# A change to a kernel

A Trainium2 kernel in Tile for eight cores. Each change is traced through the code before it is run; then its result is given, and at the end why.

## The inputs

From the reference program:

~~~python
D_MODEL = 1024
BATCH = 1
SEQ = 512
DEPTH = 1
SB_HEADS = 8
SB_HEAD_DIM = 64
SB_WIDTH = SB_HEADS * SB_HEAD_DIM
SB_BLOCK = 128
POOL_WINDOWS = (2, 4, 8, 16)
POOL_GROUPS = 4
POOL_GROUP_DIM = 64
POOL_WIDTH = POOL_GROUPS * POOL_GROUP_DIM
GM_GROUPS = 4
GM_GROUP_DIM = 64
GM_WIDTH = GM_GROUPS * GM_GROUP_DIM
GM_CHUNK = 128
N_BRANCH = 3
D_FF = 4 * D_MODEL
RMS_EPS = 1e-6
IN_SIZES = (SB_WIDTH, SB_WIDTH, SB_WIDTH, POOL_WIDTH, GM_WIDTH, GM_WIDTH, N_BRANCH * D_MODEL)
D_IN = sum(IN_SIZES)
IN_SPLITS = tuple(int(s) for s in np.cumsum(IN_SIZES)[:-1])
kernel_name = "hybrid_stickbreak_pool_gmlp_block"
_drawn_inputs = setup_float32
def setup_float32(seed: int = 0) -> dict:
    key = jax.random.key(0)
    ks = jax.random.split(key, 18)
    def nrm(k, shape, scale):
        return jax.random.normal(k, shape, jnp.float32) * scale
    def gain(k, shape):
        return 1.0 + 0.05 * jax.random.normal(k, shape, jnp.float32)
    return {
        "x": nrm(ks[0], (BATCH, SEQ, D_MODEL), 1.0),
        "w_in": nrm(ks[1], (DEPTH, D_MODEL, D_IN), D_MODEL ** -0.5),
        "w_pool": nrm(ks[2], (DEPTH, POOL_GROUPS, POOL_GROUP_DIM, POOL_GROUP_DIM), POOL_GROUP_DIM ** -0.5),
        "pool_scale": gain(ks[3], (DEPTH, POOL_WIDTH)),
        "gm_gain": gain(ks[4], (DEPTH, GM_WIDTH)),
        "w_spatial": nrm(ks[5], (DEPTH, GM_GROUPS, GM_CHUNK, GM_CHUNK), GM_CHUNK ** -0.5),
        "b_spatial": gain(ks[6], (DEPTH, GM_GROUPS, GM_CHUNK)),
        "w_br_sb": nrm(ks[7], (DEPTH, SB_WIDTH, D_MODEL), SB_WIDTH ** -0.5),
        "w_br_pool": nrm(ks[8], (DEPTH, POOL_WIDTH, D_MODEL), POOL_WIDTH ** -0.5),
        "w_br_gm": nrm(ks[9], (DEPTH, GM_WIDTH, D_MODEL), GM_WIDTH ** -0.5),
        "w_out": nrm(ks[10], (DEPTH, D_MODEL, D_MODEL), D_MODEL ** -0.5),
        "g_mix_pre": gain(ks[11], (DEPTH, D_MODEL)),
        "g_mix_post": gain(ks[12], (DEPTH, D_MODEL)),
        "g_ff_pre": gain(ks[13], (DEPTH, D_MODEL)),
        "g_ff_post": gain(ks[14], (DEPTH, D_MODEL)),
        "w_ff_in": nrm(ks[15], (DEPTH, D_MODEL, D_FF), D_MODEL ** -0.5),
        "w_ff_out": nrm(ks[16], (DEPTH, D_FF, D_MODEL), D_FF ** -0.5),
    }
def setup_float32(seed=0):
    import zlib
    import numpy as np
    out = dict(_drawn_inputs(seed))
    spreads = {}
    factors = {'gm_gain': 4.758, 'b_spatial': 3.078}
    for name, (base, spread) in spreads.items():
        noise = np.random.default_rng([zlib.crc32(name.encode()), seed]).standard_normal(out[name].shape)
        drawn = base * np.exp(spread * noise) if base else spread * noise
        out[name] = __import__('jax').numpy.asarray(drawn.astype(out[name].dtype))
    for name, factor in factors.items():
        out[name] = (out[name] * factor).astype(out[name].dtype)
    return out
def setup_inputs():
    return {k: jnp.asarray(v).astype(jnp.bfloat16) for k, v in setup_float32(0).items()}
~~~

## The kernel

This version passes the check below.

~~~python
import numpy as np
import ml_dtypes
from concourse import mybir, bass
from concourse import replica_groups as rg
BF = mybir.dt.bfloat16
F32 = mybir.dt.float32
AF = mybir.ActivationFunctionType
OP = mybir.AluOpType
ET = mybir.EngineType
GROUPS = [list(range(8))]
EPS = 1e-6
S8 = ("core_a", "core_b", "hbm")
LNSET = "natural_log_exp_and_others"
GESET = "gelu_apprx_tanh_and_others"
def input_shard_spec():
    return {
        "x": (None, S8, None),
        "w_spatial": (None, None, "hbm", None),
        "b_spatial": (None, None, "hbm"),
        "w_br_sb": (None, None, S8),
        "w_br_pool": (None, None, S8),
        "w_br_gm": (None, None, S8),
        "w_out": (None, S8, None),
        "w_ff_in": (None, None, S8),
        "w_ff_out": (None, S8, None),
    }
def pool_bands():
    b = np.zeros((2, 80, 4, 64), np.float32)
    for v in range(2):
        for g in range(4):
            w = 2 ** (g + 1)
            for t in range(64):
                n = min(t + 1, w) if v == 0 else w
                b[v, t + 17 - w:t + 17, g, t] = 1.0 / n
                b[v, t + 16, g, t] -= 1.0
    return b.astype(ml_dtypes.bfloat16)
def kernel(tc, ins, outs):
    nc = tc.nc
    with tc.sbuf_pool(name="sb", bufs=1) as sb, tc.psum_pool(name="ps", bufs=1) as pp:
        with tc.manual_schedule(engines={ET.PE, ET.Activation, ET.DVE, ET.SP}):
            body(tc, nc, ins, outs[0], sb, pp)
def body(tc, nc, ins, out, sb, pp):
    V, A, G, T, SP = nc.vector, nc.scalar, nc.gpsimd, nc.tensor, nc.sync
    def bank(i, shape, dt=F32):
        return pp.tile(shape, dt, tag=f"b{i}", name=f"b{i}")
    def st(shape, dt, name):
        return sb.tile(shape, dt, name=name)
    def mm(out, lhsT, rhs, start, stop):
        return T.matmul(out, lhsT, rhs, start=start, stop=stop, skip_group_check=True)
    def after(load, dep):
        tc.add_manual_dep(load.ins, dep.ins.name, mybir.DependencyInfo(mybir.DependencyClass.Sync, mybir.DependencyReason.DATA), reason="order")
    def gather(dst, src, pat, stream, **kw):
        with tc.collective(replica_groups=GROUPS, shared_outs=[dst], sems=1, stream=stream) as cc:
            inc = cc.remote_dma_broadcast_einops(dst, src, remote_sem=cc.sems[0], **pat, **kw)
            cc.wait_inc(cc.sems[0], inc, acquire=[dst])
        return cc.last_trigger
    gr1 = st([8, 128], BF, "gr1")
    A.dma_start(out=gr1[:], in_=ins["g_mix_pre"][0].rearrange("(k p) -> k p", p=128))
    A.preload_act_table_set(LNSET)
    xs = st([64, 1024], BF, "xs")
    SP.dma_start(out=xs[:], in_=ins["x"][0])
    wr = ins["w_in"][0].rearrange("(k p) n -> p k n", p=128)
    wqk = st([128, 8, 128], BF, "wqk")
    wv = st([128, 8, 64], BF, "wv")
    wuv = st([128, 8, 512], BF, "wuv")
    SP.dma_start(out=wuv[:, 0:4], in_=wr[:, 0:4, 1792:2304])
    SP.dma_start(out=wuv[:, 4:8], in_=wr[:, 4:8, 1792:2304])
    pid = nc.partition_id()
    SP.dma_start(out=wqk[:, :, 0:64], in_=wr[:, :, bass.ds(pid * 64, 64)])
    SP.dma_start(out=wqk[:, :, 64:128], in_=wr[:, :, bass.ds(pid * 64 + 512, 64)])
    gr = st([20, 128], BF, "gr")
    for i, nm in enumerate(("g_mix_post", "g_ff_pre")):
        SP.dma_start(out=gr[8 * i:8 * i + 8], in_=ins[nm][0].rearrange("(k p) -> k p", p=128))
    for i, nm in enumerate(("pool_scale", "gm_gain")):
        SP.dma_start(out=gr[16 + 2 * i:18 + 2 * i], in_=ins[nm][0].rearrange("(k p) -> k p", p=128))
    wsp = st([64, 4, 128], BF, "wsp")
    bd = st([128, 2, 128], BF, "bd")
    bb = st([128, 2, 64], BF, "bb")
    ident = st([128, 128], BF, "ident")
    dum = st([128, 512], BF, "dum")
    V.memset(dum[:], 0.0)
    pdum = bank(4, [128, 512])
    def dummies(n, b=None):
        p = pdum if b is None else bank(b, [128, 512])
        for i in range(n):
            mm(p[:], dum[:, 0:128], dum[:], True, True)
    G.memset(ident[:], 0.0)
    G.affine_select(out=ident[:], in_=ident[:], compare_op=OP.not_equal, fill=1.0, base=0, pattern=[[-1, 128]], channel_multiplier=1)
    epst = st([128, 1], F32, "epst")
    V.memset(epst[:], 4 * EPS)
    negm = st([128, 128], BF, "negm")
    G.memset(negm[:], 0.0)
    G.affine_select(out=negm[:], in_=negm[:], compare_op=OP.is_gt, fill=-1e30, base=0, pattern=[[1, 128]], channel_multiplier=-1)
    negu = st([128, 128], BF, "negu")
    G.memset(negu[:], -1.0)
    G.affine_select(out=negu[:], in_=negu[:], compare_op=OP.is_ge, fill=0.0, base=0, pattern=[[-1, 128]], channel_multiplier=1)
    causal = st([64, 192], BF, "causal")
    G.memset(causal[:], 1.0)
    G.affine_select(out=causal[:], in_=causal[:], compare_op=OP.is_ge, fill=0.0, base=-64, pattern=[[1, 192]], channel_multiplier=-1)
    nones = st([128, 128], BF, "nones")
    V.memset(nones[:], -1.0)
    ones = st([128, 128], BF, "ones")
    V.memset(ones[:], 1.0)
    hT = st([128, 8, 528], BF, "hT")
    V.memset(hT[:, :, 0:16], 0.0)
    qT = st([128, 512], BF, "qT")
    kT = st([128, 512], BF, "kT")
    vz = st([128, 4, 128], BF, "vz")
    ss2 = st([64, 2], F32, "ss2")
    scr = st([64, 1024], BF, "scr")
    A.activation(scr[:, 0:512], xs[:, 0:512], AF.Square, accum_out=ss2[:, 0:1])
    V.scalar_tensor_tensor(out=scr[:, 512:1024], in0=xs[:, 512:1024], scalar=1.0 / 1024, in1=xs[:, 512:1024], op0=OP.mult, op1=OP.mult, accum_out=ss2[:, 1:2])
    pg1 = bank(1, [128, 8], BF)
    dummies(3)
    T.transpose(pg1[:], gr1[:], ident[0:8, 0:8])
    g1 = st([128, 8], F32, "g1")
    V.tensor_scalar(out=ss2[:, 1:2], in0=ss2[:, 1:2], scalar1=EPS, scalar2=None, op0=OP.add)
    eps1 = st([64, 1], F32, "eps1")
    V.memset(eps1[:], EPS)
    rsx = st([64, 1], F32, "rsx")
    A.activation(rsx[:], ss2[:, 0:1], AF.Ln, bias=ss2[:, 1:2], scale=1.0 / 1024)
    A.activation(rsx[:], rsx[:], AF.Exp, scale=-0.5)
    A.preload_act_table_set(GESET)
    pw = bank(6, [64, 2, 4, 64], BF)
    V.tensor_copy(g1[:], pg1[:])
    dg = st([64, 64], BF, "dg")
    V.tensor_scalar(out=dg[:], in0=ident[0:64, 0:64], scalar1=rsx[:], scalar2=None, op0=OP.mult)
    px = [bank(b, [128, 4, 64]) for b in (0, 7)]
    for k in range(8):
        mm(px[k // 4][:, k % 4], xs[:, 128 * k:128 * k + 128], dg[:], True, True)
    dummies(1)
    hsr = st([128, 8, 64], BF, "hsr")
    for c in range(4):
        s = slice(2 * c, 2 * c + 2)
        ev1 = V.tensor_tensor(hsr[:, s], px[c // 2][:, 2 * (c % 2):2 * (c % 2) + 2], g1[:, s].unsqueeze(2).to_broadcast([128, 2, 64]), OP.mult)
        trig = gather(hT[:, s, 16:528], hsr[:, s], dict(repeat="R p k f -> S p k (R f)"), f"h{c}")
    ev = st([128, 2, 8, 256], BF, "ev")
    V.memset(qT[64:128], 0.0)
    V.memset(kT[64:128], 0.0)
    V.memset(bd[:], 0.0)
    V.memset(vz[:], 0.0)
    wp = st([128, 8, 256], BF, "wp")
    after(SP.dma_start(out=wv[:], in_=wr[:, :, bass.ds(pid * 64 + 1024, 64)]), ev1)
    SP.dma_start(out=wsp[:], in_=ins["w_spatial"][0].rearrange("g t p -> t g p"))
    SP.dma_start(out=wp[:], in_=wr[:, :, 1536:1792])
    for h in range(2):
        SP.dma_start(out=bb[64 * h:64 * h + 64],
                     in_=ins["b_spatial"][0].rearrange("(t h) s -> h t s", h=2)[h].partition_broadcast(64))
        SP.dma_start(out=bd[64 * h:64 * h + 64, :, 64 * h:64 * h + 64],
                     in_=ins["w_pool"][0].rearrange("(t h) c d -> h c t d", h=2)[h])
    pband = st([80, 4, 64], BF, "pband")
    bands = nc.inline_tensor(pool_bands())
    SP.dma_start(out=pband[:], in_=bands[bass.ds((pid + 7) // 8, 1)].rearrange("v s g t -> s (v g) t"))
    wg = st([128, 3, 8, 128], BF, "wg")
    hp = st([128, 8, 80], BF, "hp")
    with tc.issue_after(trig.ins):
        G.tensor_copy(hp[:, :, 16:80], hsr[:])
    puv = bank(2, [128, 128 + 256])
    pu, pvv = puv[:, 0:128], puv[0:64, 128:384]
    mm(pu[:, 0:64], wuv[:, 0, 0:128], hsr[:, 0], True, False)
    for k in range(8):
        mm(pvv, hsr[:, k], wuv[:, k, 256:512], False, k == 7)
    for k in range(8):
        for t in range(2):
            if k or t:
                mm(pu[:, 64 * t:64 * t + 64], wuv[:, k, 128 * t:128 * t + 128], hsr[:, k], False, k == 7)
    pgv = bank(5, [128, 20], BF)
    T.transpose(pgv[:], gr[:], ident[0:20, 0:20])
    pxo = bank(1, [128, 8, 64], BF)
    for k in range(8):
        T.transpose(pxo[:, k], xs[:, 128 * k:128 * k + 128], ident[0:64, 0:64])
    gu = st([128, 128], F32, "gu")
    gvv = st([64, 256], F32, "gvv")
    A.activation(gvv[:], pvv, AF.Gelu_apprx_tanh)
    A.activation(gu[:], pu, AF.Gelu_apprx_tanh)
    A.preload_act_table_set(LNSET)
    sv = st([64, 1], F32, "sv")
    scv = st([64, 256], F32, "scv")
    V.scalar_tensor_tensor(out=scv[:], in0=gvv[:], scalar=1.0, in1=gvv[:], op0=OP.mult, op1=OP.mult, accum_out=sv[:])
    rsv = st([64, 1], F32, "rsv")
    A.activation(rsv[:], sv[:], AF.Ln, bias=eps1[:], scale=1.0 / 256)
    A.activation(rsv[:], rsv[:], AF.Exp, scale=-0.5)
    pq = [bank(7, [128, 256]), bank(0, [128, 256])]
    order = [(k, i) for k in range(6) for i in (1, 0)] + [(6, 1), (7, 1), (6, 0), (7, 0)]
    for k, i in order:
        mm(pq[i][:], wqk[:, k], hT[:, k, 16 + 256 * i:272 + 256 * i], k == 0, k == 7)
    A.activation(qT[0:64, 256:512], pq[1][0:64], AF.Copy, scale=0.125)
    V.tensor_copy(kT[0:64, 256:512], pq[1][64:128])
    A.activation(qT[0:64, 0:256], pq[0][0:64], AF.Copy, scale=0.125)
    kev = V.tensor_copy(kT[0:64, 0:256], pq[0][64:128])
    vn = st([64, 256], BF, "vn")
    vop = V.tensor_scalar(out=vn[:], in0=gvv[:], scalar1=rsv[:], scalar2=None, op0=OP.mult)
    vall = st([64, 8, 256], BF, "vall")
    gather(vall[:], vn[:], dict(repeat="R p f -> S p R f"), "vn")
    V.tensor_copy(hp[:, :, 0:16], hT[:, :, bass.ds(pid * 64, 16)])
    vch = st([64, 2, 256], BF, "vch")
    after(SP.dma_start(out=wg[:, 2], in_=wr[:, :, bass.ds(pid * 128 + 2304 + 2048, 128)]), vop)
    gvec = st([128, 20], F32, "gvec")
    V.tensor_copy(gvec[:], pgv[:])
    gpost, g2, psc, gmgain = gvec[:, 0:8], gvec[:, 8:16], gvec[:, 16:18], gvec[:, 18:20]
    xo = st([128, 8, 64], BF, "xo")
    V.tensor_copy(xo[:], pxo[:])
    gpg2 = st([128, 8], F32, "gpg2")
    V.tensor_tensor(gpg2[:], gpost, g2, OP.mult)
    xg2 = st([128, 8, 64], F32, "xg2")
    G.tensor_tensor(xg2[:], xo[:], g2.unsqueeze(2).to_broadcast([128, 8, 64]), OP.mult)
    G.tensor_copy(vch[:], vall[:, bass.ds((pid // 2) * 2, 2)])
    units = {0: [(2, 256, 512, 0), (3, 384, 512, 256)],
             1: [(1, 256, 512, 0), (0, 256, 512, 256)],
             2: [(0, 0, 256, 0), (1, 128, 256, 256)]}
    width = {0: 384, 1: 512, 2: 384}
    z = {}
    E = st([128, 3, 512], F32, "E")
    L = st([128, 3, 512], BF, "L")
    at = st([128, 3, 512], BF, "at")
    for b in range(3):
        z[b] = bank(3 + b, [128, width[b]])
        first = True
        for (j, t0, t1, o) in units[b]:
            mm(z[b][:, o:o + t1 - t0], kT[:, 128 * j:128 * j + 128], qT[:, t0:t1], first, False)
            first = False
            if t0 <= 128 * j < t1:
                oo = o + 128 * j - t0
                mm(z[b][:, oo:oo + 128], ident[:], negm[:], False, False)
    def softplus(b):
        w = width[b]
        A.activation(E[:, b, 0:w], z[b][:], AF.Exp)
        A.activation(E[:, b, 0:w], E[:, b, 0:w], AF.Ln, bias=1.0)
        return V.scalar_tensor_tensor(out=L[:, b, 0:w], in0=E[:, b, 0:w], scalar=44.0, in1=z[b][:], op0=OP.min, op1=OP.max)
    def prob(b):
        A.activation(at[:, b, 0:width[b]], z[b][:], AF.Exp)
    wvp = bank(1, [128, 4, 64])
    for n in range(4):
        for k in range(8):
            mm(wvp[:, n], hT[:, k, 16 + 128 * n:144 + 128 * n], wv[:, k], n == 0 and k == 0, k == 7)
    wst = st([64, 2, 4, 64], BF, "wst")
    softplus(0)
    V.tensor_copy(vz[:, :, 0:64], wvp[:])
    after(SP.dma_start(out=wg[:, 0], in_=wr[:, :, bass.ds(pid * 128 + 2304, 128)]), kev)
    SP.dma_start(out=wg[:, 1], in_=wr[:, :, bass.ds(pid * 128 + 2304 + 1024, 128)])
    mm(z[0][:, 256:384], negu[:], L[:, 0, 256:384], False, True)
    mm(z[0][:, 128:256], nones[:], L[:, 0, 256:384], False, False)
    mm(z[0][:, 0:256], negu[:], L[:, 0, 0:256], False, True)
    for m in range(2):
        for g in range(4):
            T.transpose(pw[:, m, g], wsp[:, g, 64 * m:64 * m + 64], ident[0:64, 0:64])
    softplus(1)
    for m in range(2):
        V.tensor_tensor(wst[:, m], pw[:, m], causal[:, bass.ds((pid % 2) * 64 + 64 - 64 * m, 64)].unsqueeze(1).to_broadcast([64, 4, 64]), OP.mult)
    softplus(2)
    prob(0)
    ppl = bank(0, [80, 256])
    def pproj(k0, k1):
        for k in range(k0, k1):
            mm(ppl[:], hp[:, k], wp[:, k], k == 0, k == 7)
    pproj(0, 4)
    for (o, own) in ((0, False), (256, True)):
        mm(z[1][:, o + 128:o + 256], nones[:], L[:, 0, 256:384], False, False)
        mm(z[1][:, o:o + 256], nones[:], L[:, 0, 0:256], False, False)
        if own:
            mm(z[1][:, o:o + 256], nones[:], L[:, 1, 0:256], False, False)
        mm(z[1][:, o:o + 256], negu[:], L[:, 1, o:o + 256], False, True)
    prob(1)
    pproj(4, 8)
    pmx = bank(2, [128, 2, 64])
    for g in range(4):
        q = slice(64 * (g % 2), 64 * (g % 2) + 64)
        for m in range(2):
            mm(pmx[q, g // 2], vch[:, m, 64 * g:64 * g + 64], wst[:, m, g], g < 2 and m == 0, m == 1)
    gm_ = st([128, 2, 64], F32, "gm_")
    gmt = st([128, 2, 64], BF, "gmt")
    V.tensor_tensor(gm_[:], pmx[:], gmgain.unsqueeze(2).to_broadcast([128, 2, 64]), OP.mult)
    V.tensor_tensor(gm_[:], gm_[:], bb[:], OP.add)
    V.tensor_tensor(gmt[:].rearrange("p t f -> p (t f)"), gm_[:].rearrange("p t f -> p (t f)"), gu[:], OP.mult)
    opg = st([128, 4, 512], BF, "opg")
    gather(opg[:, 2:4], gmt[:], dict(repeat="R p t f -> S p t (R f)"), "gm")
    P = st([80, 256], BF, "P")
    pmb = st([128, 2, 64], BF, "pmb")
    mm(z[2][:, 256:384], negu[:], L[:, 2, 256:384], False, True)
    mm(z[2][:, 128:256], nones[:], L[:, 2, 256:384], False, False)
    mm(z[2][:, 0:256], negu[:], L[:, 2, 0:256], False, True)
    prob(2)
    A.preload_act_table_set(GESET)
    def halves(ap):
        return ap.rearrange("p k (r h f) -> p k h r f", h=2, f=32)
    hTv = halves(hT[:, :, 16:528])
    th = st([128, 2, 3, 256], BF, "th")
    sg = st([128, 3, 256], F32, "sg")
    mg = st([128, 2, 3, 256], BF, "mg")
    mT = st([128, 2, 256], BF, "mT")
    pg, br = {}, {}
    def gate(hf, b, bk, ks=(0, 8)):
        if ks[0] == 0:
            pg[hf, b] = bank(bk, [128, 8, 32])
        for k in range(*ks):
            mm(pg[hf, b][:], wg[:, b, k], hTv[:, k, hf], k == 0, k == 7)
        if ks[1] == 8:
            p = pg[hf, b][:].rearrange("p r f -> p (r f)")
            if hf == 0:
                A.activation(th[:, hf, b], p, AF.Tanh, scale=0.5)
            else:
                A.activation(sg[:, b], p, AF.Exp, scale=-1.0)
    def sigmoid(b, part=None):
        if part != 1:
            A.activation(sg[:, b], sg[:, b], AF.Ln, bias=1.0)
        if part != 0:
            A.activation(th[:, 1, b], sg[:, b], AF.Exp, scale=-1.0)
    po = bank(1, [128, 512])
    oT = st([64, 512], BF, "oT")
    osb = st([128, 4, 512], BF, "osb")
    pat_o = dict(repeat="R (p c) f -> S (R p) c f", sizes={"c": 4})
    mm(po[:, 256:512], vz[:, 2], at[:, 0, 0:256], True, False)
    mm(po[:, 384:512], vz[:, 3], at[:, 0, 256:384], False, False)
    mm(po[:, 256:512], vz[:, 1], at[:, 1, 0:256], False, False)
    mm(po[:, 256:512], vz[:, 0], at[:, 1, 256:512], False, True)
    oev0 = V.tensor_copy(oT[:, 256:512], po[0:64, 256:512])
    V.tensor_copy(P[:], ppl[:])
    gather(osb[:, :, 256:512], oT[:, 256:512], pat_o, "oa")
    gate(0, 2, 6, (0, 4))
    mm(po[:, 0:256], vz[:, 0], at[:, 2, 0:256], False, False)
    mm(po[:, 128:256], vz[:, 1], at[:, 2, 256:384], False, True)
    oev = V.tensor_copy(oT[:, 0:256], po[0:64, 0:256])
    gather(osb[:, :, 0:256], oT[:, 0:256], pat_o, "ob")
    pwin = bank(2, [128, 2, 64])
    for g in range(4):
        mm(pwin[64 * (g % 2):64 * (g % 2) + 64, g // 2], P[:, 64 * g:64 * g + 64], pband[:, g], g < 2, True)
    V.tensor_copy(pmb[:], pwin[:])
    gate(0, 2, 6, (4, 8))
    pl = bank(2, [128, 2, 64])
    for t in range(2):
        mm(pl[:, t], bd[:, t], pmb[:, t], t == 0, True)
    plm = st([128, 2, 64], BF, "plm")
    ple = V.tensor_tensor(plm[:], pl[:], psc.unsqueeze(2).to_broadcast([128, 2, 64]), OP.mult)
    gather(opg[:, 0:2], plm[:], dict(repeat="R p t f -> S p t (R f)"), "pl")
    wbs = st([128, 4, 128], BF, "wbs")
    wbp = st([128, 4, 128], BF, "wbp")
    wo = st([128, 1024], BF, "wo")
    gfb = st([128, 256], BF, "gfb")
    SP.dma_start(out=wbp[:, 2:4], in_=ins["w_br_gm"][0].rearrange("(t p) n -> p t n", p=128))
    after(SP.dma_start(out=wbs[:], in_=ins["w_br_sb"][0].rearrange("(P c) n -> P c n", c=4)), oev0)
    after(SP.dma_start(out=wbp[:, 0:2], in_=ins["w_br_pool"][0].rearrange("(t p) n -> p t n", p=128)), oev)
    SP.dma_start(out=wo[:], in_=ins["w_out"][0])
    gfsrc = ins["g_ff_post"][0].rearrange("(q c) -> q c", q=4)
    SP.dma_start(out=gfb[:], in_=gfsrc.partition_broadcast(32))
    w1 = st([128, 8, 512], BF, "w1")
    w2 = st([128, 4, 1024], BF, "w2")
    w1r = ins["w_ff_in"][0].rearrange("(k p) n -> p k n", p=128)
    w2r = ins["w_ff_out"][0].rearrange("(m p) n -> p m n", p=128)
    def load_w1(ks, dep):
        for k in ks:
            ld = SP.dma_start(out=w1[:, 2 * k:2 * k + 2], in_=w1r[:, 2 * k:2 * k + 2])
            if k == ks[0]:
                after(ld, dep)
    def load_w2(ks, dep=None):
        for k in ks:
            ld = SP.dma_start(out=w2[:, k], in_=w2r[:, k])
            if dep is not None and k == ks[0]:
                after(ld, dep)
    load_w1((0, 1), ple)
    quad = st([128, 128], F32, "quad")
    qtab = nc.inline_tensor(np.kron(np.eye(32), np.ones((4, 4))).astype(np.float32))
    SP.dma_start(out=quad[:], in_=qtab[:])
    osv, opv = halves(osb[:]), halves(opg[:])
    def branch(hf, b, bk):
        br[hf, b] = bank(bk, [128, 8, 32])
        nk = 4 if b == 0 else 2
        for k in range(nk):
            lhs = wbs[:, k] if b == 0 else wbp[:, 2 * (b - 1) + k]
            rhs = osv[:, k, hf] if b == 0 else opv[:, 2 * (b - 1) + k, hf]
            mm(br[hf, b][:], lhs, rhs, k == 0, k == nk - 1)
    def gating(hf, b):
        V.scalar_tensor_tensor(out=mg[:, hf, b], in0=th[:, hf, b], scalar=1.0 if hf == 0 else 2.0, in1=br[hf, b][:].rearrange("p r f -> p (r f)"),
                               op0=OP.add if hf == 0 else OP.mult, op1=OP.mult)
    def merge(hf):
        gating(hf, 2)
        gating(hf, 0)
        V.tensor_tensor(mg[:, hf, 2], mg[:, hf, 2], mg[:, hf, 0], OP.add)
        gating(hf, 1)
        V.tensor_tensor(mT[:, hf], mg[:, hf, 1], mg[:, hf, 2], OP.add)
    yo = st([128, 2, 8, 256], BF, "yo")
    ry = st([128, 2, 8, 8, 32], BF, "ry")
    a2a = dict(rearrange="R p n (S f) -> S p R n f")
    sq = st([128, 2, 8, 32], BF, "sq")
    yg = st([128, 2, 8, 32], F32, "yg")
    ygg = st([128, 2, 8, 32], F32, "ygg")
    rs = st([128, 2, 32], F32, "rs")
    hs = st([128, 2, 8, 32], BF, "hs")
    h2 = st([128, 2, 8, 256], BF, "h2")
    py, pss = {}, {}
    def yproj(hf, banks):
        for i in range(4):
            pn = bank(banks[i], [128, 2, 256])
            for n in (2 * i, 2 * i + 1):
                mm(pn[:, n % 2], wo[:, 128 * n:128 * n + 128], mT[:, hf], n % 2 == 0, True)
            ns = slice(2 * i, 2 * i + 2)
            if i % 2 == 0:
                A.activation(yo[:, hf, ns], pn[:], AF.Copy)
            else:
                e = V.tensor_copy(yo[:, hf, ns], pn[:])
            gather(ry[:, hf, :, ns], yo[:, hf, ns], a2a, f"y{hf}{i}")
        return e
    def ysum(hf, i, bk, cs=(0, 1)):
        if cs[0] == 0:
            py[hf, i] = bank(bk, [128, 4, 32])
        for c in cs:
            for r in range(8):
                mm(py[hf, i][:, 2 * c:2 * c + 2], ident[:], ry[:, hf, r, 4 * i + 2 * c:4 * i + 2 * c + 2], c == 0 and r == 0, r == 7)
        if cs[-1] == 0:
            return
        h = slice(4 * i, 4 * i + 4)
        A.activation(sq[:, hf, h], py[hf, i][:], AF.Square)
        V.tensor_tensor(ygg[:, hf, h], py[hf, i][:], gpg2[:, h].unsqueeze(2).to_broadcast([128, 4, 32]), OP.mult)
    yt = st([128, 4, 8, 32], BF, "yt")
    yt2 = st([128, 2, 8, 32], BF, "yt2")
    ys = st([128, 8, 32], F32, "ys")
    def ysum_v(hf, i):
        h = slice(4 * i, 4 * i + 4)
        V.tensor_tensor(yt[:, :, h], ry[:, hf, 0:4, h], ry[:, hf, 4:8, h], OP.add)
        V.tensor_tensor(yt2[:, :, h], yt[:, 0:2, h], yt[:, 2:4, h], OP.add)
        V.tensor_tensor(ys[:, h], yt2[:, 0, h], yt2[:, 1, h], OP.add)
        py[hf, i] = ys[:, h]
        A.activation(sq[:, hf, h], py[hf, i], AF.Square)
        V.tensor_tensor(ygg[:, hf, h], py[hf, i], gpg2[:, h].unsqueeze(2).to_broadcast([128, 4, 32]), OP.mult)
    def ystat(hf, bk):
        pss[hf] = bank(bk, [128, 32])
        for n in range(8):
            mm(pss[hf][:], ones[:], sq[:, hf, n], n == 0, n == 7)
        A.activation(rs[:, hf], pss[hf][:], AF.Ln, bias=epst[:], scale=1.0 / 1024)
        A.activation(rs[:, hf], rs[:, hf], AF.Exp, scale=-0.5)
    def hidden(hf):
        f = slice(32 * hf, 32 * hf + 32)
        rsb = rs[:, hf].unsqueeze(1).to_broadcast([128, 4, 32])
        hh = [slice(0, 4), slice(4, 8)]
        for s in hh:
            V.tensor_tensor(ygg[:, hf, s], ygg[:, hf, s], rsb, OP.mult)
        for c, s in enumerate(hh):
            V.tensor_tensor(hs[:, hf, s], ygg[:, hf, s], xg2[:, s, f], OP.add)
            gather(h2[:, hf, s], hs[:, hf, s], dict(repeat="R p k f -> S p k (R f)"), f"d{hf}{c}")
    x2 = st([128, 2, 2, 32, 4], BF, "x2")
    x2n = st([128, 2, 256], BF, "x2n")
    s2 = st([128, 2], F32, "s2")
    ev2 = st([128, 2], F32, "ev2")
    v2 = st([128, 2], F32, "v2")
    scr2 = st([128, 256], F32, "scr2")
    def residual(hf):
        f = slice(32 * hf, 32 * hf + 32)
        rsb = rs[:, hf].unsqueeze(1).to_broadcast([128, 8, 32])
        for i in range(2):
            h = slice(4 * i, 4 * i + 4)
            V.tensor_tensor(yg[:, hf, h], py[hf, i][:] if hf == 0 else py[hf, i], gpost[:, h].unsqueeze(2).to_broadcast([128, 4, 32]), OP.mult)
        V.tensor_tensor(yg[:, hf], yg[:, hf], rsb, OP.mult)
        V.tensor_tensor(x2[:, hf].rearrange("p j f q -> p q j f"), yg[:, hf].rearrange("p (q j) f -> p q j f", j=2), xo[:, :, f].rearrange("p (q j) f -> p q j f", j=2), OP.add)
    def xnat(hf, bk):
        px2 = bank(bk, [128, 2, 128], BF)
        for j in range(2):
            T.transpose(px2[:, j], x2[:, hf, j].rearrange("p f q -> p (f q)"), ident[:])
        V.tensor_copy(x2n[:, hf], px2[:].rearrange("p j f -> p (j f)"))
    hid = st([128, 2, 4, 256], BF, "hid")
    rl = st([128, 2, 4, 256], BF, "rl")
    ph = {}
    def ff1(hf, b, hooks=()):
        ph[hf] = [bank(i, [128, 2, 256]) for i in b]
        order = [(k, m) for k in range(4) for m in range(4)] + [(k, m) for mp in range(2) for k in range(4, 8) for m in (2 * mp, 2 * mp + 1)]
        hooks = dict(hooks)
        for i, (k, m) in enumerate(order):
            mm(ph[hf][m // 2][:, m % 2], w1[:, k, 128 * m:128 * m + 128], h2[:, hf, k], k == 0 and m % 2 == 0, k == 7)
            if i + 1 in hooks:
                hooks[i + 1]()
    def relu(hf, i):
        A.activation(rl[:, hf, 2 * i:2 * i + 2], ph[hf][i][:], AF.Relu)
        V.tensor_tensor(hid[:, hf, 2 * i:2 * i + 2], rl[:, hf, 2 * i:2 * i + 2], rl[:, hf, 2 * i:2 * i + 2], OP.mult)
    gate(0, 0, 7)
    branch(0, 2, 3)
    gate(0, 1, 0, (0, 4))
    branch(0, 0, 4)
    gate(0, 1, 0, (4, 8))
    A.preload_act_table_set(LNSET)
    branch(0, 1, 5)
    merge(0)
    gate(1, 2, 1, (0, 6))
    dep = yproj(0, (2, 6, 7, 0))
    load_w1((2, 3), dep)
    load_w2((0, 1))
    gate(1, 2, 1, (6, 8))
    sigmoid(2)
    gate(1, 0, 3, (0, 6))
    ysum(0, 0, 4, (0,))
    gate(1, 0, 3, (6, 8))
    ysum(0, 0, 4, (1,))
    branch(1, 2, 1)
    ysum(0, 1, 2)
    sigmoid(0)
    branch(1, 0, 7)
    gating(1, 2)
    ystat(0, 0)
    gate(1, 1, 5)
    gating(1, 0)
    G.tensor_tensor(mg[:, 1, 2], mg[:, 1, 2], mg[:, 1, 0], OP.add)
    hidden(0)
    branch(1, 1, 6)
    dummies(3, 0)
    sigmoid(1)
    gating(1, 1)
    V.tensor_tensor(mT[:, 1], mg[:, 1, 1], mg[:, 1, 2], OP.add)
    def hook0():
        dep = yproj(1, (3, 5, 1, 6))
        load_w2((2, 3), dep)
        residual(0)
    def hook1():
        ysum_v(1, 0)
        ysum_v(1, 1)
    ff1(0, (7, 0), ((8, hook0), (20, hook1), (24, lambda: relu(0, 0)), (32, lambda: ystat(1, 1))))
    hidden(1)
    spid = SP.partition_id()
    relu(0, 1)
    yp0 = st([128, 2, 8, 32, 4], BF, "yp0")
    yp1 = st([128, 2, 2, 8, 16, 4], BF, "yp1")
    rec0 = st([128, 2, 8, 128], BF, "rec0")
    rec1 = st([128, 2, 2, 8, 64], BF, "rec1")
    pf = {}
    sf = st([128, 2, 2], F32, "sf")
    fg = st([128, 2, 2, 128], F32, "fg")
    ff = st([128, 2], F32, "ff")
    e2e = dict(rearrange="R p (S x) -> S p R x")
    def collect(hf, sl):
        own, others = ev[sl, hf, 0], ev[sl, hf, 1:8]
        with tc.collective(replica_groups=GROUPS, shared_outs=[others], sems=1, stream=f"f{hf}{sl.start}") as cc:
            for arm in tc.SwitchCoreId([ET.Pool]):
                rank = arm.logical % 8
                node = arm.node_id_4
                def phys(r):
                    return rg.logical_to_physical_core_id(arm.logical - rank + r, node)
                if rank:
                    peer = rg.CoreAddress.from_physical(phys(0))
                    cc.remote_dma(ev[sl, hf, rank], own, remote_sem=cc.sems[0], pid=peer.pnc, routing_id=peer.rid,
                                  dma_engine_mask=rg.get_dma_mask_from_physical(arm.pa.phys, phys(0)))
                else:
                    cc.wait_entry_barrier(synchronizes=[others])
                    total = sum(rg.get_dma_mask_from_physical(phys(r), arm.pa.phys).bit_count() for r in range(1, 8))
                    cc.wait_inc(cc.sems[0], total, acquire=[others])
    ov = out[0].rearrange("(r h s) (q j) -> h (s q) r j", r=8, h=2, q=4)
    ALL = slice(0, 128)
    def evac(eng, dst, pn, f):
        o, i = dst.rearrange("p s f q -> p q s f"), pn[:].rearrange("p q (s f) -> p q s f", f=f)
        if eng is V:
            return V.tensor_copy(o, i)
        else:
            return A.activation(o, i, AF.Copy)
    def ff2a(j, banks, engs):
        pn = [bank(b, [128, 2, 256]) for b in banks]
        order = [(qp, m) for mp in range(2) for qp in range(2) for m in (2 * mp, 2 * mp + 1)] if j == 0 else [(qp, m) for qp in range(2) for m in range(4)]
        for qp, m in order:
            for q in range(2):
                n = 4 * qp + 2 * q + j
                mm(pn[qp][:, q], w2[:, m, 128 * n:128 * n + 128], hid[:, 0, m], m == 0 and q == 0, m == 3)
            if m == 3:
                evac(engs[qp], yp0[:, j, :, :, 2 * qp:2 * qp + 2], pn[qp], 32)
        gather(rec0[:, j], yp0[:, j].rearrange("p s f q -> p (s f q)"), e2e, f"e{j}")
    def ff2b_mm(c, j, pn, b, w, ms):
        for m in ms:
            for q in range(w):
                n = 2 * (b * w + q) + j
                mm(pn[:, q], w2[:, m, 128 * n:128 * n + 128], hid[:, 1, m].rearrange("p (r f) -> p r f", f=32)[:, :, 16 * c:16 * c + 16],
                   m == 0 and q == 0, m == 3)
    def ff2b_send(c, j):
        return gather(rec1[:, c, j], yp1[:, c, j].rearrange("p s f q -> p (s f q)"), e2e, f"e{c}{j}")
    def ff2b(c, j, banks, engs):
        w = 4 // len(banks)
        for b in range(len(banks)):
            pn = bank(banks[b], [128, w, 128])
            ff2b_mm(c, j, pn, b, w, range(4))
            evac(engs[b], yp1[:, c, j, :, :, b * w:b * w + w], pn, 16)
        return ff2b_send(c, j)
    fs1 = st([128, 2, 4, 128], BF, "fs1")
    fs = st([128, 2, 2, 128], BF, "fs")
    def ffpre(j):
        V.tensor_tensor(fs1[:, j], rec0[:, j, 0:4], rec0[:, j, 4:8], OP.add)
        V.tensor_tensor(fs[:, j], fs1[:, j, 0:2], fs1[:, j, 2:4], OP.add)
    def ffsum(hf, j, bk, sl, src, n):
        p = bank(bk, [128, 128])
        for r in range(n):
            mm(p[sl], src[:, r], ident[:], r == 0, r == n - 1)
        A.activation(scr2[sl, 0:128], p[sl], AF.Square, accum_out=sf[sl, hf, j:j + 1])
        V.tensor_tensor(fg[sl, hf, j], p[sl], gfb[sl, 128 * j:128 * j + 128], OP.mult)
    def stat2(hf, bk):
        A.activation(scr2[:], x2n[:, hf], AF.Square, accum_out=s2[:, hf:hf + 1])
        ps2 = bank(bk, [128, 1])
        mm(ps2[:], quad[:], s2[:, hf:hf + 1], True, True)
        h = slice(hf, hf + 1)
        V.tensor_scalar(out=v2[:, h], in0=ps2[:], scalar1=1.0 / 1024, scalar2=EPS, op0=OP.mult, op1=OP.add)
        V.scalar_tensor_tensor(out=ev2[:, h], in0=v2[:, h], scalar=EPS, in1=v2[:, h], op0=OP.mult, op1=OP.mult)
    def final0(hf, sl, bk):
        psf = bank(bk, [128, 1])
        for j in range(2):
            mm(psf[sl], quad[sl, sl], sf[sl, hf, j:j + 1], j == 0, j == 1)
        A.activation(ff[sl, hf:hf + 1], psf[sl], AF.Ln, bias=ev2[sl, hf:hf + 1], scale=1.0 / 1024)
        A.activation(ff[sl, hf:hf + 1], ff[sl, hf:hf + 1], AF.Exp, scale=-0.5)
        V.scalar_tensor_tensor(out=ev[sl, hf, 0], in0=fg[sl, hf].rearrange("p j i -> p (j i)"), scalar=ff[sl, hf:hf + 1], in1=x2n[sl, hf], op0=OP.mult, op1=OP.add)
    def final1(hf, sl, engs, last):
        with tc.issue_after(last.ins):
            collect(hf, sl)
        n = 8 // len(engs)
        with tc.If(spid == 0):
            for i, eng in enumerate(engs):
                eng.dma_start(out=ov[hf, sl, n * i:n * i + n], in_=ev[sl, hf, n * i:n * i + n])
    C0, C1 = slice(0, 64), slice(64, 128)
    ff2a(0, (1, 2), (A, V))
    xnat(0, 6)
    residual(1)
    ff2a(1, (3, 5), (V, A))
    stat2(0, 4)
    ffpre(0)
    def hook2():
        xnat(1, 4)
        ffsum(0, 0, 2, ALL, fs[:, 0], 2)
        ffpre(1)
    def hook3():
        ffsum(0, 1, 6, ALL, fs[:, 1], 2)
    ff1(1, (7, 0), ((16, hook2), (24, lambda: relu(1, 0)), (28, hook3)))
    relu(1, 1)
    pn0, pn1 = bank(3, [128, 4, 128]), bank(5, [128, 4, 128])
    ff2b_mm(0, 0, pn0, 0, 4, (0, 1))
    ff2b_mm(0, 1, pn1, 0, 4, (0, 1))
    final0(0, ALL, 1)
    ff2b_mm(0, 0, pn0, 0, 4, (2, 3))
    evac(V, yp1[:, 0, 0], pn0, 16)
    ff2b_send(0, 0)
    ff2b_mm(0, 1, pn1, 0, 4, (2, 3))
    evac(A, yp1[:, 0, 1], pn1, 16)
    last = ff2b_send(0, 1)
    final1(0, ALL, (SP,), last)
    stat2(1, 4)
    ff2b(1, 0, (0,), (V,))
    last = ff2b(1, 1, (1, 3), (A, V))
    ffsum(1, 0, 4, C0, rec1[:, 0, 0], 8)
    ffsum(1, 1, 6, C0, rec1[:, 0, 1], 8)
    ffsum(1, 0, 2, C1, rec1[:, 1, 0], 8)
    final0(1, C0, 7)
    final1(1, C0, (SP,), last)
    ffsum(1, 1, 5, C1, rec1[:, 1, 1], 8)
    final0(1, C1, 0)
    final1(1, C1, (SP,), last)
~~~

## The check

Each version is built for the chip and then run in the instruction-level simulator with its race detector on. The run must end, and the outputs must be finite and agree with the reference within bounds. A version can fail by a data race, a semaphore race, a deadlock, NaN or inf, wrong values, a read of memory that it has not written, or a refusal by the build. The simulator fills memory that was never written with NaN and refuses most reads of bytes that still belong to an earlier tile. Tile gives a tile its slot at its first write; tiles of one tag take their slots in the order in which the code first writes them, while other ready work may be reordered; a deadlock over slots is found when the kernel is built. The race detector takes semaphore waits and drains, with what follows from them, as order. Queue order serves between TensorE's matmuls and transposes, except in the row-tile case below; on another engine it does not order a compute instruction's write after an earlier compute instruction's read, whatever the distance. It also counts as data races, when nothing orders them, two engines on one PSUM bank and 32-partition quadrant, reads included; two matmuls from different row tiles of one tiling mode into one bank and quadrant; and two Pool instructions in which different Q7 cores both read or both write the same 16 partitions, the cores being counted from each operand's start partition. A wait on an engine's compute instruction covers its earlier compute instructions. Most reads of SBUF or PSUM bytes last written under another tensor's name are refused, padding included.

## Change 1, to the kernel above

~~~diff
--- before.py
+++ after.py
@@ -415,12 +415,11 @@
     ys = st([128, 8, 32], F32, "ys")
     def ysum_v(hf, i):
         h = slice(4 * i, 4 * i + 4)
+        py[hf, i] = ys[:, h]
         V.tensor_tensor(yt[:, :, h], ry[:, hf, 0:4, h], ry[:, hf, 4:8, h], OP.add)
         V.tensor_tensor(yt2[:, :, h], yt[:, 0:2, h], yt[:, 2:4, h], OP.add)
         V.tensor_tensor(ys[:, h], yt2[:, 0, h], yt2[:, 1, h], OP.add)
-        py[hf, i] = ys[:, h]
         A.activation(sq[:, hf, h], py[hf, i], AF.Square)
-        V.tensor_tensor(ygg[:, hf, h], py[hf, i], gpg2[:, h].unsqueeze(2).to_broadcast([128, 4, 32]), OP.mult)
     def ystat(hf, bk):
         pss[hf] = bank(bk, [128, 32])
         for n in range(8):
@@ -428,6 +427,8 @@
         A.activation(rs[:, hf], pss[hf][:], AF.Ln, bias=epst[:], scale=1.0 / 1024)
         A.activation(rs[:, hf], rs[:, hf], AF.Exp, scale=-0.5)
     def hidden(hf):
+        if hf == 1:
+            V.tensor_tensor(ygg[:, 1], ys[:], gpg2[:].unsqueeze(2).to_broadcast([128, 8, 32]), OP.mult)
         f = slice(32 * hf, 32 * hf + 32)
         rsb = rs[:, hf].unsqueeze(1).to_broadcast([128, 4, 32])
         hh = [slice(0, 4), slice(4, 8)]
@@ -467,7 +468,11 @@
             if i + 1 in hooks:
                 hooks[i + 1]()
     def relu(hf, i):
+        relu_a(hf, i)
+        relu_v(hf, i)
+    def relu_a(hf, i):
         A.activation(rl[:, hf, 2 * i:2 * i + 2], ph[hf][i][:], AF.Relu)
+    def relu_v(hf, i):
         V.tensor_tensor(hid[:, hf, 2 * i:2 * i + 2], rl[:, hf, 2 * i:2 * i + 2], rl[:, hf, 2 * i:2 * i + 2], OP.mult)
     gate(0, 0, 7)
     branch(0, 2, 3)
@@ -505,14 +510,13 @@
     def hook0():
         dep = yproj(1, (3, 5, 1, 6))
         load_w2((2, 3), dep)
-        residual(0)
-    def hook1():
-        ysum_v(1, 0)
-        ysum_v(1, 1)
-    ff1(0, (7, 0), ((8, hook0), (20, hook1), (24, lambda: relu(0, 0)), (32, lambda: ystat(1, 1))))
-    hidden(1)
+    ff1(0, (7, 0), ((8, hook0), (24, lambda: relu_a(0, 0))))
     spid = SP.partition_id()
-    relu(0, 1)
+    ysum_v(1, 0)
+    relu_v(0, 0)
+    relu_a(0, 1)
+    ysum_v(1, 1)
+    relu_v(0, 1)
     yp0 = st([128, 2, 8, 32, 4], BF, "yp0")
     yp1 = st([128, 2, 2, 8, 16, 4], BF, "yp1")
     rec0 = st([128, 2, 8, 128], BF, "rec0")
@@ -546,7 +550,7 @@
             return V.tensor_copy(o, i)
         else:
             return A.activation(o, i, AF.Copy)
-    def ff2a(j, banks, engs):
+    def ff2a(j, banks, engs, hook=None):
         pn = [bank(b, [128, 2, 256]) for b in banks]
         order = [(qp, m) for mp in range(2) for qp in range(2) for m in (2 * mp, 2 * mp + 1)] if j == 0 else [(qp, m) for qp in range(2) for m in range(4)]
         for qp, m in order:
@@ -555,6 +559,8 @@
                 mm(pn[qp][:, q], w2[:, m, 128 * n:128 * n + 128], hid[:, 0, m], m == 0 and q == 0, m == 3)
             if m == 3:
                 evac(engs[qp], yp0[:, j, :, :, 2 * qp:2 * qp + 2], pn[qp], 32)
+            if (qp, m) == (1, 1) and hook:
+                hook()
         gather(rec0[:, j], yp0[:, j].rearrange("p s f q -> p (s f q)"), e2e, f"e{j}")
     def ff2b_mm(c, j, pn, b, w, ms):
         for m in ms:
@@ -582,13 +588,13 @@
             mm(p[sl], src[:, r], ident[:], r == 0, r == n - 1)
         A.activation(scr2[sl, 0:128], p[sl], AF.Square, accum_out=sf[sl, hf, j:j + 1])
         V.tensor_tensor(fg[sl, hf, j], p[sl], gfb[sl, 128 * j:128 * j + 128], OP.mult)
-    def stat2(hf, bk):
+    def sq2(hf):
         A.activation(scr2[:], x2n[:, hf], AF.Square, accum_out=s2[:, hf:hf + 1])
-        ps2 = bank(bk, [128, 1])
-        mm(ps2[:], quad[:], s2[:, hf:hf + 1], True, True)
-        h = slice(hf, hf + 1)
-        V.tensor_scalar(out=v2[:, h], in0=ps2[:], scalar1=1.0 / 1024, scalar2=EPS, op0=OP.mult, op1=OP.add)
-        V.scalar_tensor_tensor(out=ev2[:, h], in0=v2[:, h], scalar=EPS, in1=v2[:, h], op0=OP.mult, op1=OP.mult)
+    def stat2(bk):
+        ps2 = bank(bk, [128, 2])
+        mm(ps2[:], quad[:], s2[:], True, True)
+        V.tensor_scalar(out=v2[:], in0=ps2[:], scalar1=1.0 / 1024, scalar2=EPS, op0=OP.mult, op1=OP.add)
+        V.scalar_tensor_tensor(out=ev2[:], in0=v2[:], scalar=EPS, in1=v2[:], op0=OP.mult, op1=OP.mult)
     def final0(hf, sl, bk):
         psf = bank(bk, [128, 1])
         for j in range(2):
@@ -604,32 +610,38 @@
             for i, eng in enumerate(engs):
                 eng.dma_start(out=ov[hf, sl, n * i:n * i + n], in_=ev[sl, hf, n * i:n * i + n])
     C0, C1 = slice(0, 64), slice(64, 128)
-    ff2a(0, (1, 2), (A, V))
-    xnat(0, 6)
-    residual(1)
-    ff2a(1, (3, 5), (V, A))
-    stat2(0, 4)
-    ffpre(0)
+    def hooks():
+        ystat(1, 3)
+        hidden(1)
+    ff2a(0, (1, 6), (A, V), hooks)
+    residual(0)
+    ff2a(1, (3, 5), (A, V))
+    def hook1():
+        xnat(0, 4)
+        ffpre(0)
+        residual(1)
     def hook2():
-        xnat(1, 4)
+        sq2(0)
         ffsum(0, 0, 2, ALL, fs[:, 0], 2)
         ffpre(1)
     def hook3():
-        ffsum(0, 1, 6, ALL, fs[:, 1], 2)
-    ff1(1, (7, 0), ((16, hook2), (24, lambda: relu(1, 0)), (28, hook3)))
+        xnat(1, 4)
+    ff1(1, (7, 0), ((4, hook1), (12, hook2), (20, hook3), (24, lambda: relu(1, 0))))
+    sq2(1)
     relu(1, 1)
     pn0, pn1 = bank(3, [128, 4, 128]), bank(5, [128, 4, 128])
     ff2b_mm(0, 0, pn0, 0, 4, (0, 1))
+    stat2(4)
+    ffsum(0, 1, 6, ALL, fs[:, 1], 2)
     ff2b_mm(0, 1, pn1, 0, 4, (0, 1))
-    final0(0, ALL, 1)
     ff2b_mm(0, 0, pn0, 0, 4, (2, 3))
     evac(V, yp1[:, 0, 0], pn0, 16)
     ff2b_send(0, 0)
+    final0(0, ALL, 1)
     ff2b_mm(0, 1, pn1, 0, 4, (2, 3))
     evac(A, yp1[:, 0, 1], pn1, 16)
     last = ff2b_send(0, 1)
     final1(0, ALL, (SP,), last)
-    stat2(1, 4)
     ff2b(1, 0, (0,), (V,))
     last = ff2b(1, 1, (1, 3), (A, V))
     ffsum(1, 0, 4, C0, rec1[:, 0, 0], 8)
~~~

### Trace

1. Hunks.
- H1 `ysum_v`: the `py[hf, i]` assignment moves up and the `ygg` multiply leaves. Touches `ys`, `ygg`.
- H2 `hidden`: adds one whole `ygg[:, 1] = ys * gpg2`, shape [128, 8, 32].
- H3: `relu` splits into `relu_a` (ScalarE, reads `ph`) and `relu_v`.
- H4: `residual(0)` leaves `hook0`. `ysum_v(1, *)` follow `ff1(0)`. `ystat(1, 1)` and `hidden(1)` leave.
- H5, H6: `ff2a` gains a hook after `(qp, m) == (1, 1)`.
- H7: `stat2` splits into `sq2(hf)` and one `stat2(bk)` over `s2[:]`, [128, 2].
- H8: the tail is reordered. `ystat(1, 3)` runs in the hook, `ff2a(0)` uses banks (1, 6), and `residual(0)` follows it. `xnat(0)`, `xnat(1)` and `stat2` use bank 4.

2. The pool is `psum_pool(name="ps", bufs=1)` with `tag=f"b{i}"`, so each tag has one slot. A new tile of a tag can be written only after every reader of the previous tile is done. PE, ACT, DVE and SP are under `manual_schedule`. The test for each bank is whether a reader of the old tile depends on something issued after the new tile's first write.

3. `residual(0)` reads `py[0, 0]` and `py[0, 1]`. `ysum(0, 0, 4, ...)` puts `py[0, 0]` in b4, and `ysum(0, 1, 2)` puts `py[0, 1]` in b2. Could either tag be taken again before the later `residual(0)`?
- Between those writes and `residual(0)` the calls use: `branch(1, 0, 7)` b7, `ystat(0, 0)` b0, `gate(1, 1, 5)` b5, `branch(1, 1, 6)` b6, `dummies(3, 0)` b0, `ff1(0)` b7 and b0, `yproj(1)` b3, b5, b1, b6, `ff2a(0)` b1 and b6, `ystat(1, 3)` b3.
- Neither b2 nor b4 appears. The old `ff2a(0, (1, 2))` would have collided, and it now reads `(1, 6)`.
- The next b4 write is `xnat(0, 4)` in `hook1`, and the next b2 write is `ffsum(0, 0, 2)` in `hook2`. Both come after `residual(0)`.

4. Sequence per tag after `ff1(0)`:
- b1: `yproj` i=2 (ScalarE copy), `ff2a(0)` `pn[0]` (evac A), `final0(0, ALL, 1)`, `ff2b(1, 1)`.
- b6: `yproj` i=3, `ff2a(0)` `pn[1]` (evac V), `ffsum(0, 1, 6)`, `ffsum(1, 1, 6)`.
- b3: `yproj` i=0, `pss[1]`, `ff2a(1)` `pn[0]`, `pn0`, `ff2b(1, 1)`.
- b5: `yproj` i=1, `ff2a(1)` `pn[1]`, `pn1`, `ffsum(1, 1, 5)`.
- b4: `py[0, 0]`, `xnat(0)`, `xnat(1)`, `ps2`, `ffsum(1, 0, 4)`.
- b7, b0: `ph[0]`, read by `relu_a(0, 0)` and `relu_a(0, 1)` before `ff1(1)`.

In each list the reader of a tile is written in the code before the next tile's first matmul. `pss[1]` is read by the `AF.Ln` inside the hook, ahead of `ff2a(1)`. No slot cycle forms.

5. `relu_a(0, 0)` at hook 24. The order is 16 entries for k 0..3, then mp=0: (4,0), (4,1) ... (7,1), entries 17 to 24. Entry 24 finishes `ph[0][0]` (m 0, 1). Entries 25 to 32 write `ph[0][1]` in b0, a different bank from b7. `relu_a(0, 1)` follows entry 32.

6. The hook in `ff2a(0)`. For j=0 the order is (0,0), (0,1), (1,0), (1,1), (0,2), (0,3), (1,2), (1,3). The hook fires after the fourth pair, while groups are open in b1 and b6. `ystat(1, 3)` starts with `n == 0` in b3. The Trainium skill, PSUM — Partial Sum Buffer, states that a first matmul clears the written-bits only in the bank holding its output, so b1 and b6 keep accumulating. `ff2a(1)` has no hook, and `and hook` skips the call.

7. Queue cycles around the hook.
- VectorE order: `ysum_v(1, 0)`, `relu_v(0, 0)`, `ysum_v(1, 1)`, `relu_v(0, 1)`, `hidden(1)`, evac of b6.
- ScalarE order: `relu_a(0, 0)`, Square `sq[:, 1, 0:4]`, `relu_a(0, 1)`, Square `sq[:, 1, 4:8]`, Ln, Exp, evac of b1.
- TensorE: m=0,1 need `hid[:, 0, 0:2]` from `relu_v(0, 0)`. `ystat` needs both Squares. m=2,3 need `relu_v(0, 1)`.

Every producer sits earlier on its queue than anything that waits on its consumer. `hidden(1)` waits on Exp, Exp on `ystat`, and `ystat` on the Squares, none of which needs later PE work. `ysum_v` waits on `ry[:, 1]` from the `y1i` gathers in `hook0`, already issued.

8. H2 operands. `ys[:, 0:4]` and `ys[:, 4:8]` are written by the two `ysum_v` calls before `hidden(1)`. `gpg2` is [128, 8] and broadcasts to [128, 8, 32], equal to the shape of `ygg[:, 1]`. Both inputs are SBUF from partition 0. The next VectorE instructions update `ygg[:, 1, s]` in place, through tile accesses that Tile tracks. The values equal the two removed halves.

9. Data chain in `ff1(1)`.
- `h2[:, 1]` comes from the `d10`, `d11` gathers in the hook.
- Hook 4: `xnat(0, 4)` reads `x2[:, 0]` from `residual(0)`. `ffpre(0)` reads `rec0[:, 0]` from gather `e0`. `residual(1)` reads `ys`, `rs[:, 1]` and `xo`, all written.
- Hook 12: `sq2(0)` reads `x2n[:, 0]`. `ffsum(0, 0, 2)` reads `fs[:, 0]`. `ffpre(1)` reads `rec0[:, 1]` from `e1`.
- Hook 20: `xnat(1, 4)` reads `x2[:, 1]` from hook 4.

The transposes and sums go to b4 and b2, and the open groups are in b7 and b0.

10. `stat2(4)` reads both columns of `s2`. Column 0 is written by `sq2(0)` at hook 12, column 1 by `sq2(1)` right after `ff1(1)`. `quad` and `s2` are both float32, contraction 128, output [128, 2] float32 in PSUM. The column count goes from 1 to 2. `v2` and `ev2` are [128, 2], and the `tensor_scalar` takes a single PSUM input. Each column is summed over groups of four partitions as before. b4 was last read by the VectorE copy of `xnat(1)`.

11. Tail accumulation. `pn0` (b3) takes m 0,1, then come `stat2` (b4), `ffsum(0, 1, 6)` (b6) and `pn1` (b5) m 0,1, then `pn0` m 2,3. `final0(0, ALL, 1)` starts in b1 while `pn1` is open in b5. All starts hit other banks. `final0(0)` reads `sf[:, 0, 0:2]`, `fg[:, 0]`, `ev2[:, 0]` and `x2n[:, 0]`, written by the two `ffsum` calls, `stat2` and `xnat(0)`. The removed `stat2(1, 4)` is covered by column 1 of `ev2`.

12. `scr2` is written only by ScalarE (`sq2(0)`, `ffsum`, `sq2(1)`, `ffsum`) and is never read, and the writes are tracked on one tile. The gathers keep their sequence on every core: `y1i`, `d10`, `d11`, `e0`, `e1`, `e00`, `e01`, `collect`. No stream, semaphore count or increment changes. No tile is added, so space is unchanged. The body of `gather`'s callee is not printed.

13. Weighing. No slot cycle, cleared group or unwritten read was found. The riskiest new access is the late PSUM read of `py[0, 1]` (b2) and `py[0, 0]` (b4) in `residual(0)`, closed by `ff2a(0, (1, 6), (A, V), hooks)` and by `residual(0)` standing before `ff1(1, ...)`. The smaller risks are the two-column float32 matmul and the tighter collective timing. The forecast is that the version passes.

Verdict before the run: it passes the check (chance of passing: 85 in 100).

### Result

The version passed the check.

## Why change 1 passed

A near version deadlocked:

~~~text
concourse.bass_interp.DeadlockException: Deadlock detected!
Tile b2_823 (needed by I-828, InstMatmult from kernel.py::49) is waiting for a slot of tag 'b2' (without tag= or offset=, a tile's tag is its name) of pool 'ps' (bufs=1); all of that tag's slots are held by b2_652.
If the tiles on a line above must be live at the same time, raise bufs= for their tag or give some of them another tag.
Core 0, ins I-829, InstMatmult from kernel.py::49 deadlocked waiting for instruction I-828, InstMatmult from kernel.py::49 to start in instruction I-829
[cut]
~~~

From that version to this one:

~~~diff
--- before.py
+++ after.py
@@ -614,7 +614,7 @@
         ystat(1, 3)
         hidden(1)
-    ff2a(0, (1, 2), (A, V), hooks)
+    ff2a(0, (1, 6), (A, V), hooks)
     residual(0)
-    ff2a(1, (6, 5), (A, V))
+    ff2a(1, (3, 5), (A, V))
     def hook1():
         xnat(0, 4)
~~~

The tightest place is the PSUM tile `py[0, 1]`, which `ysum(0, 1, 2)` puts in tag `b2`. The change moves its last reader, `residual(0)`, from `hook0` to after `ff2a(0, ...)`. The pool has `bufs=1`, so `b2` has one slot and a new tile of that tag waits until the old tile's readers finish; this rule comes from the code and from the message.

The near version kept `ff2a(0, (1, 2), (A, V), hooks)`, so `pn[1]` asks for `b2`. The message shows it: a matmul needs `b2_823` while `b2_652` holds the slot. The message names tiles only by number; by the code, `pn[1]` is the one `b2` tile that the differing lines remove, and `py[0, 1]` is the `b2` tile written just before it. The slot is freed only by `residual(0)`, which stands on the manually ordered VectorE queue behind `hidden(1)` and the evacuation of `pn[1]`. `hidden(1)` needs `rs[:, 1]` from `ystat(1, 3)`, whose matmuls follow the blocked one on TensorE. The cycle is closed.

`ff2a(0, (1, 6), (A, V), hooks)` avoids it: the previous `b6` tile, from `yproj(1, (3, 5, 1, 6))`, is copied out in `hook0`. The next `b2` write, `ffsum(0, 0, 2, ...)`, and the next `b4` write, `xnat(0, 4)`, follow `residual(0)`. In the earlier kernel `(1, 2)` was safe because `residual(0)` ran in `hook0`. No run of the move of `ff2a(1)` from (6, 5) to (3, 5) alone is shown; neither pair uses `b2`. The pass is a simulator result.

On a chip. No chip run of this version is shown, and a pass in the simulator leaves that open.

The trace in hindsight. Step 3 decided it: it placed `py[0, 1]` in `b2`, listed the tags taken before `residual(0)`, and said that `(1, 2)` would collide, which the near run confirms. Its list is incomplete without being wrong: `branch(1, 2, 1)` in `b1` and `gate(1, 0, 3, ...)` in `b3` also fall after the first `b4` write, and neither uses `b2` or `b4`. Step 12 rested on the unprinted body of the collective calls. The result settles, for the simulator, the two doubts of step 13: the two-column float32 matmul in `stat2(4)` and the collective timing.

To carry over. When the last reader of a PSUM tile in a one-slot tag moves later, list every tile of that tag first written between the old and the new place of the read. On manually ordered queues, such a tile deadlocks if the moved reader stands behind work that needs it.
